# A change to a kernel

A Trainium2 kernel in Tile. Each change is traced through the code before it is run; then its result is given, and at the end why.

## The inputs

From the reference program:

~~~python
D_MODEL = 2048
BATCH = 1
SEQ = 256
DEPTH = 1
DEC_BATCH = 8
DEC_SEQ = 4
PAST_LEN = 2048
PAGE_SIZE = 128
RET_HEADS = 4
RET_DK = 128
RET_DV = 256
RET_CHUNK = 64
ROPE_BASE = 10000.0
GDN_HEADS = 8
GDN_DK = 128
GDN_DV = 128
GDN_CONV = 4
GDN_CHUNK = 64
GDN_QKV = GDN_HEADS * (2 * GDN_DK + GDN_DV)
GLA_HEADS = 4
GLA_DK = 128
GLA_DV = 256
GLA_LOWRANK = 16
GLA_GATE_NORM = 16.0
GLA_CHUNK = 16
N_BRANCH = 3
BRANCH_WIDTH = RET_HEADS * RET_DV
D_FF = -(-8 * D_MODEL // (3 * 256)) * 256
EPS = 1e-6
STATE_SCALE = 0.5
IN_SIZES = [RET_HEADS * RET_DK, RET_HEADS * RET_DK, RET_HEADS * RET_DV, RET_HEADS * RET_DV,
            GDN_QKV, GDN_HEADS, GDN_HEADS, GDN_HEADS * GDN_DV,
            GLA_HEADS * GLA_DK, GLA_HEADS * GLA_DK, GLA_HEADS * GLA_DV, GLA_LOWRANK, GLA_HEADS * GLA_DV,
            N_BRANCH * D_MODEL]
IN_OFFSETS = [sum(IN_SIZES[:i]) for i in range(1, len(IN_SIZES))]
D_IN = sum(IN_SIZES)
_drawn_inputs = setup_inputs
def setup_inputs(seed: int = 0) -> dict:
    key = jax.random.key(seed)
    ks = jax.random.split(key, 24)
    f32 = jnp.float32
    nrm = lambda k, shape, scale: jax.random.normal(k, shape, f32) * scale
    dt = jnp.exp(jax.random.uniform(ks[10], (DEPTH, GDN_HEADS), f32, math.log(1e-3), math.log(0.1)))
    return {
        "x_prompt": nrm(ks[0], (BATCH, SEQ, D_MODEL), 1.0),
        "x_sample": nrm(ks[1], (DEC_BATCH, DEC_SEQ, D_MODEL), 1.0),
        "state_ret": nrm(ks[2], (DEPTH, DEC_BATCH, RET_HEADS, RET_DK, RET_DV), STATE_SCALE),
        "state_gdn": nrm(ks[3], (DEPTH, DEC_BATCH, GDN_HEADS, GDN_DK, GDN_DV), STATE_SCALE),
        "state_gdn_conv": nrm(ks[4], (DEPTH, DEC_BATCH, GDN_CONV - 1, GDN_QKV), 1.0),
        "state_gla": nrm(ks[5], (DEPTH, DEC_BATCH, GLA_HEADS, GLA_DK, GLA_DV), STATE_SCALE),
        "norm_mix": 1.0 + nrm(ks[6], (DEPTH, D_MODEL), 0.02),
        "norm_ffn": 1.0 + nrm(ks[7], (DEPTH, D_MODEL), 0.02),
        "norm_final": 1.0 + nrm(ks[8], (D_MODEL,), 0.02),
        "w_in": nrm(ks[9], (DEPTH, D_MODEL, D_IN), D_MODEL ** -0.5),
        "b_merge": nrm(ks[11], (DEPTH, N_BRANCH * D_MODEL), 0.02),
        "gdn_conv_w": nrm(ks[12], (DEPTH, GDN_CONV, GDN_QKV), GDN_CONV ** -0.5),
        "gdn_a_log": jnp.log(jax.random.uniform(ks[13], (DEPTH, GDN_HEADS), f32, 1.0, 16.0)),
        "gdn_dt_bias": dt + jnp.log(-jnp.expm1(-dt)),
        "gdn_norm": 1.0 + nrm(ks[14], (DEPTH, GDN_DV), 0.02),
        "gla_w_up": nrm(ks[15], (DEPTH, GLA_LOWRANK, GLA_HEADS * GLA_DK), GLA_LOWRANK ** -0.5),
        "gla_b_up": nrm(ks[16], (DEPTH, GLA_HEADS * GLA_DK), 0.02),
        "gla_norm": 1.0 + nrm(ks[17], (DEPTH, GLA_DV), 0.02),
        "w_branch": nrm(ks[18], (DEPTH, N_BRANCH, BRANCH_WIDTH, D_MODEL), BRANCH_WIDTH ** -0.5),
        "w_o": nrm(ks[19], (DEPTH, D_MODEL, D_MODEL), D_MODEL ** -0.5),
        "w_gate_up": nrm(ks[20], (DEPTH, D_MODEL, 2 * D_FF), D_MODEL ** -0.5),
        "w_down": nrm(ks[21], (DEPTH, D_FF, D_MODEL), D_FF ** -0.5),
    }
def setup_inputs(seed=0):
    import zlib
    import numpy as np
    out = dict(_drawn_inputs(seed))
    spreads = {}
    factors = {'norm_ffn': 4.233,
     'norm_final': 2.853,
     'b_merge': 8.0,
     'gdn_norm': 8.0,
     'gla_b_up': 6.511,
     'gla_norm': 8.0}
    for name, (base, spread) in spreads.items():
        noise = np.random.default_rng([zlib.crc32(name.encode()), seed]).standard_normal(out[name].shape)
        drawn = base * np.exp(spread * noise) if base else spread * noise
        out[name] = jnp.asarray(drawn.astype(out[name].dtype))
    for name, factor in factors.items():
        out[name] = (out[name] * factor).astype(out[name].dtype)
    return out
~~~

## The kernel

This version passes the check below. Parts that the changes do not touch are left out, as marked.

~~~python
import math
from contextlib import ExitStack
import numpy as np
import concourse.bass as bass
import concourse.tile as tile
from concourse import mybir
from concourse._compat import with_exitstack
F32 = mybir.dt.float32
F32R = mybir.dt.float32r
I32 = mybir.dt.int32
AF = mybir.ActivationFunctionType
ALU = mybir.AluOpType
PSUM = bass.MemoryType.PSUM
DRAM = bass.MemoryType.DRAM
P = 128
D = 2048
NPR = 256
NB = 8
NT = 4
NS = NB * NT
T = NPR + NS
KT = D // P
EPS = 1e-6
FF = 5632
FFB = FF // P
PARTS = (24, 20)
WIDE = 512
CHUNK = 256
DK = 128
PAST = 2048
GROUPS = ((0, 128), (128, 128), (256, 32))
LEVELS = (1, 2, 4, 8, 16, 32, 64)
CW = 3 + NPR + NB * (3 + NT)
CO = CW - 3
CA = 320
R1 = 4
R2 = 6
EV = 9
O_RQ, O_RK, O_RV, O_RG = 0, 512, 1024, 2048
O_GQ, O_GK, O_GV = 3072, 4096, 5120
O_DA, O_DZ = 6144, 6160
O_LQ, O_LK, O_LV, O_LLR, O_LG = 7184, 7696, 8208, 9232, 9248
O_MG = 10272
RET_LG = [math.log1p(-(2.0 ** (-5.0 - h))) for h in range(4)]
MAT_NM, MAT_LV, MAT_N = 0, 1, 8
SM_NM, SM_RD, SM_N = 0, 32, 160
CC_KP, CC_KS, CC_N = 0, 8, 12
def shape_consts():
# ... lines 49 to 52 left out
    pos = np.concatenate([np.arange(NPR), PAST + np.tile(np.arange(NT), NB)]).astype(np.float32)
# ... lines 54 to 81 left out
    return {"c_rot": rot, "c_mats": mats, "c_decay": dec, "c_small": sm, "c_bmask": bm, "c_cols": cols, "c_qdec": qdec,
            "c_lv32": lv32, "c_eye8": np.tile(np.eye(8, dtype=np.float32).reshape(1, 64), (72, 1)),
            "c_ident": np.eye(P, dtype=np.float32)}
def blocks(t):
    return [t[:, k] for k in range(t.shape[1])]
class Trunk:
    def __init__(self, ctx, tc, ins, outs):
        self.ctx, self.tc, self.nc = ctx, tc, tc.nc
        self.i, self.o = ins, outs
        self.uid = 0
        self.active = []
        self.turn = 0
    def nm(self, s):
        self.uid += 1
        return f"{s}_{self.uid}"
    def pool(self, name, bufs=1, stack=None, **kw):
        return (stack or self.ctx).enter_context(self.tc.tile_pool(name=name, bufs=bufs, **kw))
    def t(self, pool, shape, tag, dt=F32, bufs=None):
        kw = {} if bufs is None else {"bufs": bufs}
        return pool.tile(list(shape), dt, tag=tag, name=self.nm(tag), **kw)
    def ps(self):
        return self.t(self.pm, (P, 512), "pm")
    def tr(self, out, in_):
        k = in_.shape[0]
        self.nc.tensor.transpose(out, in_, self.ident[:k, :k])
    def mm(self, out, lhsT, rhs, start=True, stop=True):
        self.nc.tensor.matmul(out, lhsT=lhsT, rhs=rhs, start=start, stop=stop)
    def act(self, out, in_, func, **kw):
        self.nc.scalar.activation(out, in_, func, **kw)
    def tt(self, out, a, b, op):
        self.nc.vector.tensor_tensor(out, a, b, op=op)
    def ts(self, out, a, s1, s2, op0, op1=None):
        if op1 is None:
            self.nc.vector.tensor_scalar(out, a, s1, None, op0=op0)
        else:
            self.nc.vector.tensor_scalar(out, a, s1, s2, op0=op0, op1=op1)
    def stt(self, out, a, s, b, op0, op1):
        self.nc.vector.scalar_tensor_tensor(out, a, s, b, op0=op0, op1=op1)
    def power(self, out, in_, e):
        c = {-0.5: self.c_mh}[e]
        n = in_.shape[0]
        self.nc.gpsimd.tensor_tensor(out, in_, c[:n].to_broadcast(list(in_.shape)), op=ALU.pow)
    def r1(self, n=P, w=T):
        return self.t(self.mx, (P, CA), "r1", bufs=R1)[:n, :w]
    def r2(self):
        return self.t(self.mx, (P, T), "r2", bufs=R2)
    def start(self, gen, rate, kind):
        self.active.append((gen, rate, kind))
    def pump(self, part=None):
        left = [rate if part is None or (k == 'gdn') == (part == 0) else 0 for _, rate, k in self.active]
        while any(left):
            for n, (gen, _, _) in enumerate(self.active):
                if left[n]:
                    left[n] -= 1
                    if next(gen, self) is self:
                        left[n] = 0
                        self.active[n] = (gen, 0, "")
        self.active = [a for a in self.active if a[1]]
    def split(self, hi, lo, src):
        self.nc.scalar.copy(hi, src)
        self.tt(lo, src, hi.bitcast(F32), ALU.subtract)
    def setup(self):
        nc, tc = self.nc, self.tc
        c = self.cp = self.pool("const")
        self.wp = self.pool("weights")
        self.xp = self.pool("xsplit")
        self.pd = self.pool("pdense", bufs=4, space=PSUM)
        self.pm = self.pool("pmix", bufs=4, space=PSUM)
# ... lines 150 to 162 left out
        XC = 256
# ... lines 164 to 183 left out
        for _ in range(8):
# ... lines 185 to 193 left out
        self.xh = self.t(self.xp, (P, KT, T), "xh", F32R)
        self.xl = self.t(self.xp, (P, KT, T), "xl", F32R)
# ... lines 196 to 213 left out
        for _ in range(2):
# ... lines 215 to 238 left out
        for n in range(4):
            cs = slice(n * 512, (n + 1) * 512)
            nc.gpsimd.tensor_scalar(out=one[:, n:n + 1], in0=self.xh[:, 10 + n, 0:1].bitcast(F32), scalar1=1.0, scalar2=1.0, op0=ALU.min, op1=ALU.max)
            for g in range(3):
                w = GROUPS[g][1]
                junk = self.t(x0, (P, 512), "junk", bufs=2)
                self.act(junk[:w], xa[:, g, cs] if g < 2 else xb[:, cs], AF.Square, scale=one[:w, n:n + 1], accum_out=ssq[:w, g, n:n + 1])
        pa = self.ps()
        self.tr(pa[:, :112], ra)
# ... lines 248 to 256 left out
        self.b_up = self.cols[:, P + 51:P + 55]
        self.rb = self.rowscale(c, self.rms(c, ssq, "rb"), "rb")
        st.close()
    def rms(self, pool, ssq, tag):
        s1 = self.t(pool, (P, 3), tag + "s", bufs=1)
        self.nc.vector.tensor_reduce(s1, ssq, axis=mybir.AxisListType.X, op=ALU.add)
        self.ts(s1, s1, 1.0 / D, EPS, ALU.mult, ALU.add)
        r = self.t(pool, (P, 3), tag + "r", bufs=1)
        self.power(r, s1, -0.5)
        return r
    def rowscale(self, pool, r, tag):
        pt = self.ps()
        for g, (t0, w) in enumerate(GROUPS):
            self.tr(pt[:, t0:t0 + w], r[:w, g:g + 1].to_broadcast([w, P]))
        out = self.t(pool, (P, T), tag)
        self.nc.vector.tensor_copy(out, pt[:, :T])
        return out
    def load(self, src, kn):
        raw = self.t(self.wp, (P, 4, CHUNK), "raw", bufs=4)
        with self.tc.high_priority():
            self.nc.sync.dma_start(out=raw[:, :kn], in_=src)
        return raw
    def wide(self, xh, xl, wv, kt, evict):
        acc, self.early = self.early or self.products4(xh, xl, wv, kt), None
        pool, tiles = acc
        for m in range(4):
            evict(m, tiles[m][:, :T])
        return pool
    def products4(self, xh, xl, wv, kt, steps=None):
        nc, tc = self.nc, self.tc
        pool, tag = ((self.pd, "pd"), (self.pm, "pm"))[self.turn]
        self.turn = 1 - self.turn
        acc = [self.t(pool, (P, 512), tag) for _ in range(4)]
        for k0 in range(0, kt, 2):
            raw = self.t(self.wp, (P, 2, WIDE), "raw", bufs=4)
            with tc.high_priority():
                nc.sync.dma_start(out=raw, in_=wv[:, k0:k0 + 2])
            for k in range(2):
                wh = self.t(self.wp, (P, WIDE), "wh", F32R, bufs=4)
                wl = self.t(self.wp, (P, WIDE), "wl", F32R, bufs=4)
                with tc.high_priority():
                    nc.scalar.copy(wh, raw[:, k])
                    self.tt(wl, raw[:, k], wh.bitcast(F32), ALU.subtract)
                kk = k0 + k
                for m in range(4):
                    ms = slice(m * P, (m + 1) * P)
                    o = acc[m][:, :T]
                    self.mm(o, wh[:, ms], xh[kk], kk == 0, False)
                    self.mm(o, wh[:, ms], xl[kk], False, False)
                    self.mm(o, wl[:, ms], xh[kk], False, kk == kt - 1)
            if steps is not None:
                next(steps)
        return (pool, tag), acc
    def dense(self, xh, xl, wv, kt, evict, perm=False):
        acc, self.early = self.early or self.products(xh, xl, wv, kt, perm), None
        for m in range(2):
            evict(m, acc[m][:, :T])
    def products(self, xh, xl, wv, kt, perm, steps=None, first=True):
        nc, tc = self.nc, self.tc
        acc = [self.t(self.pd, (P, 512), "pd") for _ in range(2)]
        k0 = 0
        while k0 < kt:
            kn = min(4, kt - k0)
            raw = self.ahead.pop(0) if self.ahead else self.load(wv[:, k0:k0 + kn], kn)
            for s in range(0, kn, 2):
                sn = min(2, kn - s)
                wh = self.t(self.wp, (P, 2, CHUNK), "wh", F32R, bufs=4)
                wl = self.t(self.wp, (P, 2, CHUNK), "wl", F32R, bufs=4)
                src = raw[:, s:s + sn]
                h, l = wh[:, :sn], wl[:, :sn]
                if perm:
                    src = src.rearrange("p k (h m two) -> p (k h) two m", two=2, h=2)
                    h, l = (z.rearrange("p k (h two m) -> p (k h) two m", two=2, h=2) for z in (h, l))
                with tc.high_priority() if first else ExitStack():
                    nc.scalar.copy(h, src)
                    self.tt(l, src, h.bitcast(F32), ALU.subtract)
                for k in range(sn):
                    kk = k0 + s + k
                    for m in range(2):
                        ms = slice(m * P, (m + 1) * P)
                        o = acc[m][:, :T]
                        self.mm(o, wh[:, k, ms], xh[kk], kk == 0, False)
                        self.mm(o, wh[:, k, ms], xl[kk], False, False)
                        self.mm(o, wl[:, k, ms], xh[kk], False, kk == kt - 1)
                    if sn == 2:
                        self.pump(k)
# ... lines 343 to 347 left out
        return acc
    def w_in(self, c0, n=CHUNK):
        return self.i["w_in"][0].rearrange("(k p) c -> p k c", p=P)[:, :, c0:c0 + n]
    def x_in(self, c0, evict, perm=False):
        self.dense(blocks(self.xh), blocks(self.xl), self.w_in(c0), KT, evict, perm)
    def gates(self):
        nc, c, m = self.nc, self.cp, self.gd
        gp = self.t(self.pd, (P, 512), "pd")
# ... lines 356 to 372 left out
        rb = self.rb
# ... lines 374 to 380 left out
    def gate_cols(self, z, bz):
# ... lines 382 to 385 left out
        self.act(bz, bz, AF.Tanh, scale=0.5)
# ... lines 387 to 389 left out
        self.act(e, e, AF.Exp, scale=-1.0)
# ... lines 391 to 424 left out
        for _ in range(8):
            yield
        pt = self.ps()
# ... lines 428 to 436 left out
        for _ in range(22):
            yield
        forget = []
        for pair in range(2):
# ... lines 441 to 444 left out
        for _, fe in forget:
            self.act(fe, fe, AF.Ln, bias=one)
        yield
        for pair, (fb, fe) in enumerate(forget):
# ... lines 449 to 452 left out
            yield
    def gdn_conv(self, pair, part):
        nc, m = self.nc, self.mx
        c0 = part * 1024 + pair * CHUNK
        b0 = c0 // P
        cat = self.t(self.gd, (P, 2, CA), "cat", bufs=2)
        nc.vector.memset(cat[:, :, 0:3], 0.0)
        srow = self.t(self.gd, (24, CHUNK), "srow", bufs=1)
        nc.sync.dma_start(out=srow, in_=self.i["state_gdn_conv"][0].rearrange("b r c -> (b r) c")[:, c0:c0 + CHUNK])
        smp = [cat[:, mm_, 3 + NPR:CW].rearrange("p (b r) -> p b r", r=7) for mm_ in range(2)]
        out = self.t(m, (P, 2, T), "ev", bufs=EV)
        def ev(mm_, pp):
            self.tt(cat[:, mm_, 3:3 + NPR], pp[:, :NPR], self.rb[:, :NPR], ALU.mult)
            self.tt(smp[mm_][:, :, 3:7], pp[:, NPR:].rearrange("p (b t) -> p b t", t=NT),
                    self.rb[:, NPR:].rearrange("p (b t) -> p b t", t=NT), ALU.mult)
        self.x_in(O_GQ + c0, ev)
        pt = self.ps()
        for mm_ in range(2):
# ... lines 471 to 473 left out
        for mm_ in range(2):
            wc = [self.cols[:, w * 24 + b0 + mm_:w * 24 + b0 + mm_ + 1] for w in range(4)]
            v, th = self.r1(w=CA), self.r1(w=CA)
            self.act(v[:, :CO], cat[:, mm_, 0:CO], AF.Copy, scale=wc[0])
            for w in range(1, 4):
                self.stt(v[:, :CO], cat[:, mm_, w:w + CO], wc[w], v[:, :CO], ALU.mult, ALU.add)
            self.act(th[:, :CO], v[:, :CO], AF.Tanh, scale=0.5)
            self.stt(out[:, mm_, :NPR], th[:, :NPR], 1.0, v[:, :NPR], ALU.add, ALU.mult)
            sv = [z[:, 3 + NPR:CW].rearrange("p (b r) -> p b r", r=7)[:, :, 0:NT] for z in (th, v)]
            self.stt(out[:, mm_, NPR:].rearrange("p (b t) -> p b t", t=NT), sv[0], 1.0, sv[1], ALU.add, ALU.mult)
        l3 = self.t(self.gd, (P, 2, 27), "l3", bufs=2)
        for mm_ in range(2):
            nc.vector.tensor_copy(l3[:, mm_].rearrange("p (b r) -> p b r", r=3),
                                  cat[:, mm_, NPR:NPR + 63].rearrange("p (b r) -> p b r", r=7)[:, :, 0:3])
        self.start(self.conv_state(l3, c0), 1, "conv")
        return out
    def conv_state(self, l3, c0):
        nc = self.nc
        yield
        yield
        pt = self.ps()
        ns = self.t(self.gd, (27, CHUNK), "ns", bufs=1)
        for mm_ in range(2):
            self.tr(pt[:27, mm_ * P:(mm_ + 1) * P], l3[:, mm_])
        nc.scalar.copy(ns, pt[:27, :CHUNK])
        nc.sync.dma_start(out=self.o["p_conv"][0, 0, :, c0:c0 + CHUNK], in_=ns[0:3])
        nc.sync.dma_start(out=self.o["s_conv"][0].rearrange("b r c -> (b r) c")[:, c0:c0 + CHUNK], in_=ns[3:27])
    def gated(self, n, c0):
        out = self.t(self.mx, (P, 2, T), "ev", bufs=EV)
        def ev(m, pp):
            th = self.r1()
            self.tt(out[:, m], pp, self.rb, ALU.mult)
            self.act(th, out[:, m], AF.Tanh, scale=0.5)
            self.stt(out[:, m], th, 1.0, out[:, m], ALU.add, ALU.mult)
        self.x_in(c0, ev)
        return out
    def finish(self, tr_ps, gate, gcol, n, blk):
        y = self.t(self.mx, (P, T), "yo", bufs=2)
        if gcol is None:
            self.tt(y, tr_ps[:, :T], gate, ALU.mult)
        else:
            self.stt(y, tr_ps[:, :T], gcol, gate, ALU.mult, ALU.mult)
        self.nc.sync.dma_start(out=self.ys[n, blk], in_=y)
    def gdn_mix(self, pair, qs, ks, vs, szs):
        nc, m = self.nc, self.gd
        gcol = self.gcol
        big = lambda tag, bufs, w=P: self.t(m, (P, P) if w == P else (NS, NS), tag if w == P else tag + "s", bufs=bufs if w == P else 2)
        hd = []
        for hh in range(2):
            h = 2 * pair + hh
            s0 = self.t(self.mx, (P, 1024), "s0", bufs=3).rearrange("p (b e) -> p b e", e=P)
            nc.sync.dma_start(out=s0, in_=self.i["state_gdn"][0, :, h].rearrange("b k e -> k b e"))
            sq = self.r2()
            nc.gpsimd.tensor_tensor(sq, qs[:, hh], qs[:, hh], op=ALU.mult)
            hd.append(dict(h=h, q=qs[:, hh], k=ks[:, hh], v=vs[:, hh], s0=s0, sq=sq))
        yield
        for z in hd:
            h, q, k, v = z["h"], z["q"], z["k"], z["v"]
            pk = self.ps()
            for g, (t0, w) in enumerate(GROUPS):
                self.tr(pk[:w, g * P:(g + 1) * P], k[:, t0:t0 + w])
                self.mm(pk[:w, 400 + g:401 + g], z["sq"][:, t0:t0 + w], self.ones[:, 0:1])
            n2 = self.t(m, (P, 2, 3), "n2", bufs=2)
            nc.vector.memset(n2, 1.0)
            kd = self.t(m, (P, 3, P), "kd", bufs=2)
            nv = self.t(m, (P, 3, P), "nv", bufs=2)
            for g, (t0, w) in enumerate(GROUPS):
                self.act(kd[:w, g], pk[:w, g * P:(g + 1) * P], AF.Square, accum_out=n2[:w, 1, g:g + 1])
            self.act(kd[:, 0:2], pk[:, 0:2 * P].rearrange("p (a b) -> p a b", b=P), AF.Copy)
# ... lines 543 to 551 left out
        for z in hd:
# ... lines 553 to 555 left out
            nbr, cj, nhn, kdc, f, f2 = (cc[:, y] for y in range(6))
            self.stt(nhn, n2[:, 1], -0.5, r[:, 1], ALU.mult, ALU.mult)
            self.stt(nbr, beta, -1.0, r[:, 1], ALU.mult, ALU.mult)
            self.tt(cj, nbr, r[:, 1], ALU.mult)
            self.tt(kdc, dk_, r[:, 1], ALU.mult)
            self.ts(f, r[:, 0], DK ** -0.5, None, ALU.mult)
            self.tt(f2, f, f, ALU.mult)
            pv = self.ps()
            for g, (t0, w) in enumerate(GROUPS):
                self.tr(pv[:w, g * P:(g + 1) * P], v[:, t0:t0 + w])
            for g, (t0, w) in enumerate(GROUPS):
                self.act(nv[:w, g], pv[:w, g * P:(g + 1) * P], AF.Copy, scale=nhn[:w, g:g + 1])
                self.act(kd[:w, g], kd[:w, g], AF.Copy, scale=kdc[:w, g:g + 1])
            z.update(nbr=nbr, cj=cj, f=f, f2=f2)
            yield
        wide = lambda tag, bufs=1: self.t(m, (P, 4, P), tag + "4", bufs=bufs)
        thin = lambda tag, bufs=1: self.t(m, (NS, 2, NS), tag + "2", bufs=bufs)
        bts, ats = (wide("bt"), thin("bt")), (wide("at"), thin("at"))
        for hh, z in enumerate(hd):
# ... lines 575 to 607 left out
        b8, u8 = (self.t(m, (72, 8, 8), tag) for tag in ("b8", "u8"))
        for dst, src in self.diag8(b8, "b", "bs"):
            nc.sync.dma_start(out=dst, in_=src)
        for _ in range(6):
# ... lines 612 to 626 left out
        for src, dst in self.diag8(u8, "u", "us"):
# ... lines 628 to 633 left out
        for _ in range(7):
# ... lines 635 to 661 left out
        pt = quad()
# ... lines 663 to 668 left out
        x64 = self.t(m, (P, 4, 64), "x64")
# ... lines 670 to 674 left out
        pt, pv = quad(), quad()
# ... lines 676 to 684 left out
        half = lambda pt: pt[:, :256].rearrange("p (a b) -> p a b", b=64)
        lo, hi = slice(0, 64), slice(64, P)
        pt = half(self.ps())
# ... lines 688 to 691 left out
        pt = half(self.ps())
# ... lines 693 to 697 left out
        for hh, z in enumerate(hd):
            for g in range(3):
                z["ch"][g]["u"] = us[0][:, 2 * g + hh] if g < 2 else us[1][:, hh]
        for gs in ((0, 2), (1,)):
# ... lines 702 to 715 left out
        gcol, k, s0 = self.gcol, z["k"], z["s0"]
# ... lines 717 to 760 left out
        self.act(yk, ov, AF.Copy, scale=fc[:w, 3:4])
# ... lines 762 to 770 left out
        for _ in range(2):
# ... lines 772 to 782 left out
    def stack_k(self, kd):
        k3 = self.t(self.mx, (3 * NS, P), "k3", F32R, bufs=2)
        self.nc.vector.tensor_copy(k3[0:NS], kd)
        self.nc.vector.tensor_copy(k3[NS:2 * NS], kd)
        self.tt(k3[2 * NS:3 * NS], kd, k3[0:NS].bitcast(F32), ALU.subtract)
        return k3
    def stack_v(self, v):
        e = v.shape[1]
        v3 = self.t(self.mx, (3 * NS, 256), "v3", F32R, bufs=2)[:, :e]
        self.nc.vector.tensor_copy(v3[0:NS], v)
        self.tt(v3[NS:2 * NS], v, v3[0:NS].bitcast(F32), ALU.subtract)
        self.nc.vector.tensor_copy(v3[2 * NS:3 * NS], v)
        return v3.bitcast(F32)
    def expand(self, v3, e, b0):
        n = 512 // e
        vx = self.t(self.mx, (3 * NS, 512), "vx", F32R, bufs=3)
        self.nc.gpsimd.tensor_tensor(vx.rearrange("p (b e) -> p b e", e=e), v3.unsqueeze(1).to_broadcast([3 * NS, n, e]),
                                     self.bmask[:, b0:b0 + n].unsqueeze(2).to_broadcast([3 * NS, n, e]), op=ALU.mult)
        return vx
    def diag8(self, t, wide, thin):
        res = []
        for name, nb, n, base in ((wide, 16, 4, 0), (thin, 4, 2, 64)):
            d = self.dg[name]
            x = d.shape[0] // nb
            v = d.rearrange("(b x) -> b x", b=nb)[:, :x - 8].rearrange("b (r y z) -> b r y z", r=8, y=n)
            for y in range(n):
                res.append((t[base + y * nb:base + (y + 1) * nb], v[:, :, y, 0:8]))
        return res
    def gdn_setup(self):
# ... lines 812 to 823 left out
        for z in range(2):
            t = self.t(self.gd, (P, NB * (2 * NS + NT)), "zkq", bufs=2)
            self.nc.vector.memset(t, 0.0)
            self.zkq.append(t)
    def gdn(self, pair):
        q = self.gdn_conv(pair, 0)
        k = self.gdn_conv(pair, 1)
        if pair == 0:
            self.gates()
        v = self.gdn_conv(pair, 2)
        sz = self.gated(2, O_DZ + pair * CHUNK)
        self.start(self.gdn_mix(pair, q, k, v, sz), 1, "gdn")
    def values(self, v):
        m, nc = self.mx, self.nc
        vt = self.t(self.wd, (P, 2, 256), "vt", bufs=2)
        vs = self.t(self.wd, (NS, 256), "vs", bufs=1)
        pt, p2 = self.ps(), self.ps()
        for e in range(2):
            for g in range(2):
                self.tr(pt[:, g * 256 + e * P:g * 256 + (e + 1) * P], v[:, e, g * P:(g + 1) * P])
            self.tr(p2[:NS, e * P:(e + 1) * P], v[:, e, NPR:])
        nc.scalar.copy(vt.rearrange("p g e -> p (g e)"), pt)
        nc.vector.tensor_copy(vs, p2[:NS, :256])
        return vt, vs
    def wide_head(self, h, st, st2, vt, vs, zq, kd, s0, state_out, p_out, decay, sg, gcols, n):
        nc, m = self.nc, self.wd
        def halves(b):
            sh = self.t(m, (P, 256), "sh", F32R, bufs=2)
            sl = self.t(m, (P, 256), "sl", F32R, bufs=4)
            src = s0[b // 4][:, b % 4]
            nc.scalar.copy(sh, src)
            nc.gpsimd.tensor_tensor(sl, src, sh.bitcast(F32), op=ALU.subtract)
            return sh, sl
        parts = [halves(b) for b in range(2)]
        yield
        po, p2 = self.ps(), self.ps()
        self.mm(po[:, 0:256], st[:, 0], vt[:, 0])
        self.mm(po[:, 256:512], st[:, 1], vt[:, 0], True, False)
        self.mm(po[:, 256:512], st[:, 2], vt[:, 1], False, True)
        for b in range(NB + 2):
            if b >= 2:
                self.mm(p2[:NS, 0:256], zq[:, b - 2, 0:NS], parts[b - 2][1], False, False)
            if b < NB - 1:
                self.mm(p2[:2 * NS, 0:256], zq[:, b], parts[b][0], b == 0, False)
            if b + 2 < NB:
                parts.append(halves(b + 2))
            if b % 2:
                yield
        self.mm(p2[:NS, 0:256], st2, vs, False, False)
        self.mm(p2[:2 * NS, 0:256], zq[:, NB - 1], parts[NB - 1][0], False, True)
        ql = self.r2()[:NS, :256]
        nc.scalar.copy(ql, p2[NS:2 * NS, 0:256])
        ys = []
        fc = self.t(m, (P, 3, 3), "fw", bufs=2)
        nc.vector.memset(fc, 1.0)
        outs = [po[:, 0:256], po[:, 256:512], p2[:NS, 0:256]]
        for g, (t0, w) in enumerate(GROUPS):
            yk = self.t(m, (P, 256), "ykw", bufs=3)[:w]
            if g < 2:
                self.act(yk, outs[g], AF.Square, accum_out=fc[:w, 0, g:g + 1])
                self.act(yk, outs[g], AF.Copy)
            else:
                self.tt(yk, outs[g], ql, ALU.add)
                self.act(ql, yk, AF.Square, accum_out=fc[:w, 0, g:g + 1])
            ys.append(yk)
        self.ts(fc[:, 1], fc[:, 0], 4.0 / 256, 4 * EPS, ALU.mult, ALU.add)
        self.power(fc[:, 2], fc[:, 1], -0.5)
        for g, (t0, w) in enumerate(GROUPS):
            self.act(ys[g], ys[g], AF.Copy, scale=fc[:w, 2, g:g + 1])
        yield
        pst = self.ps()
        self.mm(pst[:, :256], kd[:, 0], vt[:, 0], True, False)
        self.mm(pst[:, :256], kd[:, 1], vt[:, 1], False, True)
        sn = self.t(m, (P, 256), "snw", bufs=1)
        nc.scalar.copy(sn, pst[:, :256])
        for dst, src in p_out(sn):
            nc.sync.dma_start(out=dst, in_=src)
        yield
        yield
        for e in range(2):
            pt = self.ps()
            for g, (t0, w) in enumerate(GROUPS):
                self.tr(pt[:, t0:t0 + w], ys[g][:, e * P:(e + 1) * P])
            self.finish(pt, sg[:, e], None if gcols is None else gcols[:, e:e + 1], n, 2 * h + e)
        yield
        k3 = self.stack_k(kd[:NS, 2])
        v3 = self.stack_v(vs)
        yield
        vx = self.expand(v3, 256, 0)
        yield
        for z in range(2):
            for y in range(2):
                b0 = 4 * z + 2 * y
                pz = self.ps()
                self.mm(pz, k3, vx)
                if b0 < 6:
                    vx = self.expand(v3, 256, b0 + 2)
                for b2 in range(2):
                    b = 2 * y + b2
                    self.stt(s0[z][:, b], s0[z][:, b], decay(4 * z + b), pz[:, b2 * 256:(b2 + 1) * 256], ALU.mult, ALU.add)
                yield
            for dst, src in state_out(s0[z], slice(4 * z, 4 * z + 4)):
                nc.sync.dma_start(out=dst, in_=src)
    def wide_state(self, state_in):
        s0 = []
        for z in range(2):
            s = self.t(self.mx, (P, 1024), "s0", bufs=3).rearrange("p (b e) -> p b e", e=256)
            for dst, src in state_in(s, slice(4 * z, 4 * z + 4)):
                self.nc.sync.dma_start(out=dst, in_=src)
            s0.append(s)
        return s0
    def evict_scaled(self, c0, perm=False):
        out = self.t(self.mx, (P, 2, T), "ev", bufs=EV)
        def ev(m, pp):
            self.tt(out[:, m], pp, self.rb, ALU.mult)
        self.x_in(c0, ev, perm)
        return out
    def rotated(self, c0):
        out = self.t(self.mx, (P, 2, T), "ev", bufs=EV)
        def ev(m, pp):
            b = self.r1()
            self.tt(b[0:64], pp[64:128], self.rot[64:128, 1], ALU.mult)
            self.tt(b[64:128], pp[0:64], self.rot[0:64, 1], ALU.mult)
            self.tt(out[:, m], pp, self.rot[:, 0], ALU.mult)
            self.tt(out[:, m], out[:, m], b, ALU.add)
        self.x_in(c0, ev, perm=True)
        return out
    def spread(self, h, q, f):
        z = self.zq[h % 2]
        dg = z.rearrange("p (b r) -> p b r", r=2 * NS + NT)
        qf = self.t(self.wd, (P, NS), "qf", bufs=2)
        self.tt(qf, q[:, NPR:], f, ALU.mult)
        q4 = qf.rearrange("p (b t) -> p b t", t=NT)
        self.nc.vector.tensor_copy(dg[:, :, 0:NT], q4)
        self.tt(dg[:, :, NS:NS + NT], q4, dg[:, :, 0:NT].bitcast(F32), ALU.subtract)
        return z[:, :NB * 2 * NS].rearrange("p (b r) -> p b r", r=2 * NS)
    def wide_setup(self):
# ... lines 961 to 966 left out
        for z in range(2):
            t = self.t(w, (P, NB * (2 * NS + NT)), "zq", F32R, bufs=2)
            nc.vector.memset(t.bitcast(F32), 0.0)
            self.zq.append(t)
        for z in range(2):
            self.tt(self.rot[:, z], self.rot[:, z], self.rb, ALU.mult)
    def ret_head(self, h, q, k, v, sg):
        nc, m = self.nc, self.wd
        def perm(st_, hbm):
            hv = hbm.rearrange("b (k two) e -> two k b e", two=2)
            return [(st_[64 * z:64 * z + 64], hv[z]) for z in range(2)]
        def s_in(t, bs):
            return perm(t, self.i["state_ret"][0, bs, h])
        def s_out(t, bs):
            return [(b, a) for a, b in perm(t, self.o["s_ret"][0, bs, h])]
        def p_out(t):
            hv = self.o["p_ret"][0, 0, h].rearrange("(k two) e -> two k e", two=2)
            return [(hv[z], t[64 * z:64 * z + 64]) for z in range(2)]
        for _ in range(4):
            yield
        s0 = self.wide_state(s_in)
        rd = self.t(m, (P, 2, P), "decay", bufs=1)
        nc.sync.dma_start(out=rd, in_=self.i["c_decay"][:, 2 * h:2 * h + 2])
        yield
        pt = self.ps()
        self.mm(pt[:, 0:256], k[:, 0:P], q[:, 0:NPR])
        self.mm(pt[:, 256:384], k[:, P:NPR], q[:, P:NPR])
        self.mm(pt[:NS, 384:384 + NS], k[:, NPR:], q[:, NPR:])
        st = self.t(m, (P, 3, P), "st", bufs=2)
        self.tt(st[:, 0:2], pt[:, 0:256].rearrange("p (a b) -> p a b", b=P), rd, ALU.mult)
        self.tt(st[:, 2], pt[:, 256:384], rd[:, 0], ALU.mult)
        st2 = self.t(self.wd, (NS, NS), "st2", bufs=2)
        self.tt(st2, pt[:NS, 384:384 + NS], self.small[:, SM_RD + 32 * h:SM_RD + 32 * h + 32], ALU.mult)
        zq = self.spread(h, q, self.qdec[:, h])
        yield
        pk = self.ps()
        kd = self.t(m, (P, 3, P), "kdw", bufs=2)
        for g, (t0, w) in enumerate(GROUPS):
            self.tr(pk[:w, g * P:(g + 1) * P], k[:, t0:t0 + w])
        for g, (t0, w) in enumerate(GROUPS):
            cc = self.ccols[:, CC_KP + 2 * h + g:CC_KP + 2 * h + g + 1] if g < 2 else self.ccols[:NS, CC_KS + h:CC_KS + h + 1]
            self.act(kd[:w, g], pk[:w, g * P:(g + 1) * P], AF.Copy, scale=cc)
        yield
        vt, vs = self.values(v)
        yield
        g4 = float(math.exp(RET_LG[h] * NT))
        yield from self.wide_head(h, st, st2, vt, vs, zq, kd, s0, s_out, p_out, lambda b: g4, sg, None, 0)
    def ret(self, pair):
        q = self.rotated(O_RQ + pair * CHUNK)
        k = self.rotated(O_RK + pair * CHUNK)
        for hh in range(2):
            h = 2 * pair + hh
            v = self.evict_scaled(O_RV + h * 256)
            sg = self.gated(2, O_RG + h * 256)
            self.start(self.ret_head(h, q[:, hh], k[:, hh], v, sg), 1, "ret")
    def gla_logits(self, pair):
        b = self.t(self.mx, (P, 2, T), "ev", bufs=EV)
        e = self.t(self.mx, (P, 2, T), "ev", bufs=EV)
        wup = self.r2()[:16, :256]
        self.nc.sync.dma_start(out=wup, in_=self.i["gla_w_up"][0][:, pair * 256:(pair + 1) * 256])
        for hh in range(2):
            h = 2 * pair + hh
            pt = self.ps()
            bu = self.b_up[:, h:h + 1]
            self.mm(pt[:, :T], wup[:, hh * P:(hh + 1) * P], self.llr)
            self.act(e[:, hh], pt[:, :T], AF.Abs, bias=bu)
            self.ts(b[:, hh], pt[:, :T], bu, 0.0, ALU.add, ALU.min)
        self.act(e, e, AF.Exp, scale=-1.0)
        return b, e
    def gla_head(self, h, q, k, v, sg, b):
        nc, m = self.nc, self.wd
        G = 1.0 / 16.0
        mk = lambda n: self.mats[:, MAT_LV + n].bitcast(I32)
        for _ in range(2):
            yield
        st = self.t(m, (P, 3, P), "st", bufs=2)
        st2 = self.t(self.wd, (NS, NS), "st2", bufs=2)
        pt = self.ps()
        self.mm(pt[:, 0:P], k[:, 0:P], q[:, 0:P])
        self.mm(pt[:, P:2 * P], k[:, P:NPR], q[:, P:NPR])
        self.mm(pt[:NS, 2 * P:2 * P + NS], k[:, NPR:], q[:, NPR:])
        self.tt(st[:, 0:3:2], pt[:, 0:2 * P].rearrange("p (a b) -> p a b", b=P),
                self.ident.unsqueeze(1).to_broadcast([P, 2, P]), ALU.mult)
        self.tt(st2, pt[:NS, 2 * P:2 * P + NS], self.ident[:NS, :NS], ALU.mult)
        io = lambda a, bs_: a[0, bs_, h].rearrange("b k e -> k b e")
        s0 = self.wide_state(lambda t, bs_: [(t, io(self.i["state_gla"], bs_))])
        for n, s in enumerate(LEVELS + (128,)):
            yield
            W = T if s < NT else NPR
            d = self.r2()
            z = self.r2()
            v4 = lambda a: a[:, :W].rearrange("p (n two s) -> p n two s", two=2, s=s)
            b4, d4 = v4(b), v4(d)
            ref = b4[:, :, 0, s - 1:s].to_broadcast([P, W // (2 * s), s])
            nc.gpsimd.tensor_tensor(d4[:, :, 0], ref, b4[:, :, 0], op=ALU.subtract)
            nc.gpsimd.tensor_tensor(d4[:, :, 1], b4[:, :, 1], ref, op=ALU.subtract)
            self.act(d[:, :W], d[:, :W], AF.Exp, scale=G)
            self.tt(v4(z)[:, :, 0], v4(k)[:, :, 0], d4[:, :, 0], ALU.mult)
            self.tt(v4(z)[:, :, 1], v4(q)[:, :, 1], d4[:, :, 1], ALU.mult)
            yield
            pt = self.ps()
            if s == 128:
                self.mm(pt[:, 0:P], z[:, 0:P], z[:, P:NPR])
                nc.scalar.copy(st[:, 1], pt[:, 0:P])
                continue
            if s >= 32:
# ... lines 1073 to 1077 left out
                for a in range(n_):
                    ps_ = slice(2 * a * s, 2 * a * s + s)
                    nc.scalar.copy(st[ps_, 0:3:2, 2 * a * s + s:2 * a * s + 2 * s], pt[ps_, 0:2 * s].rearrange("p (a b) -> p a b", b=s))
                continue
            for g in range(2):
# ... lines 1083 to 1089 left out
        yield
        r4 = lambda a: a.rearrange("p (b t) -> p b t", t=NT)
        bs = r4(b[:, NPR:])
        dec = self.r2()
        eb = self.t(self.wd, (P, NS), "geb", bufs=2)
        self.act(eb, b[:, NPR:], AF.Exp, scale=G)
        zq = self.spread(h, q, eb)
        self.ts(dec[:, :NPR], b[:, :NPR], b[:, NPR - 1:NPR], None, ALU.subtract)
        self.tt(r4(dec[:, NPR:]), bs, bs[:, :, NT - 1:NT].to_broadcast([P, NB, NT]), ALU.subtract)
        self.act(dec, dec, AF.Exp, scale=-G)
        self.tt(dec, dec, k, ALU.mult)
        yield
        pk = self.ps()
        kd = self.t(m, (P, 3, P), "kdw", bufs=2)
        for g, (t0, w) in enumerate(GROUPS):
            self.tr(pk[:w, g * P:(g + 1) * P], dec[:, t0:t0 + w])
        nc.vector.tensor_copy(kd[:, 0:2], pk[:, 0:2 * P].rearrange("p (a b) -> p a b", b=P))
        nc.vector.tensor_copy(kd[:NS, 2], pk[:NS, 2 * P:3 * P])
        yield
        vt, vs = self.values(v)
        yield
        yield from self.wide_head(h, st, st2, vt, vs, zq, kd, s0,
                                  lambda t, bs_: [(io(self.o["s_gla"], bs_), t)],
                                  lambda t: [(self.o["p_gla"][0, 0, h], t)],
                                  lambda bb: eb[:, NT * bb + NT - 1:NT * bb + NT], sg, self.g_gla, 2)
    def gla(self, pair):
        b = self.t(self.mx, (P, 2, T), "ev", bufs=EV)
        self.nc.sync.dma_start(out=b, in_=self.fsum[pair])
        q = self.t(self.mx, (P, 2, T), "ev", bufs=EV)
        def evq(m, pp):
            self.stt(q[:, m], pp, DK ** -0.5, self.rb, ALU.mult, ALU.mult)
        self.x_in(O_LQ + pair * CHUNK, evq)
        k = self.evict_scaled(O_LK + pair * CHUNK)
        for hh in range(2):
            h = 2 * pair + hh
            v = self.evict_scaled(O_LV + h * 256)
            sg = self.gated(2, O_LG + h * 256)
            self.start(self.gla_head(h, q[:, hh], k[:, hh], v, sg, b[:, hh]), 1, "gla")
    def branch(self, n, order, emit=None):
        nc = self.nc
        wb = self.i["w_branch"][0, n].rearrange("(k p) c -> p k c", p=P)
        yh, yl = [], []
        for k in range(8):
            yr = self.t(self.bp, (P, T), "yr", bufs=2)
            nc.sync.dma_start(out=yr, in_=self.ys[n, k])
            h = self.t(self.bp, (P, T), "yh", F32R, bufs=8)
            l = self.t(self.bp, (P, T), "yl", F32R, bufs=8)
            self.split(h, l, yr)
            yh.append(h)
            yl.append(l)
        W = WIDE if n else CHUNK
        for j in range(D // W):
            th = [self.t(self.bp, (P, T), "bt", bufs=8) for _ in range(W // P)]
            def evg(m, pp):
                blk = n * KT + W // P * j + m
                self.tt(th[m], pp, self.rb, ALU.mult)
                self.act(th[m], th[m], AF.Tanh, scale=0.5, bias=self.hbm[:, blk:blk + 1])
            if n:
                self.wide(blocks(self.xh), blocks(self.xl), self.w_in(O_MG + n * D + j * W, W), KT, evg)
            else:
                self.x_in(O_MG + j * W, evg)
            def evb(m, pp):
                k = W // P * j + m
                self.stt(th[m], th[m], 1.0, pp, ALU.add, ALU.mult)
                if order == 0:
                    nc.sync.dma_start(out=self.accd[k], in_=th[m])
                elif order == 1:
                    a = self.t(self.bp, (P, T), "yr", bufs=2)
                    nc.sync.dma_start(out=a, in_=self.accd[k])
                    self.tt(self.acc[k], a, th[m], ALU.add)
                else:
                    self.tt(self.acc[k], self.acc[k], th[m], ALU.add)
                    emit(k, self.acc[k])
            (self.wide if n else self.dense)(yh, yl, wb[:, :, j * W:(j + 1) * W], 8, evb)
    def accs(self):
        return [self.t(self.ap, (P, T), "acc", bufs=KT) for _ in range(KT)]
    def merge_out(self, merged, bp):
        nc = self.nc
        self.x2 = self.accs()
        xh = self.t(self.xp, (P, KT, T), "xh", F32R)
        xl = self.t(self.xp, (P, KT, T), "xl", F32R)
        tot = self.t(bp, (P, T), "tot", bufs=1)
        wo = self.i["w_o"][0].rearrange("(k p) c -> p k c", p=P)
        for j in range(D // WIDE):
            def ev(m, pp):
                k = 4 * j + m
                xr = self.t(bp, (P, T), "xres", bufs=3)
                nc.sync.dma_start(out=xr, in_=self.xT[k])
                a = self.x2[k]
                self.tt(a, pp, xr, ALU.add)
                gc = self.g_ffn[:, k:k + 1]
                self.act(xh[:, k], a, AF.Copy, scale=gc)
                self.stt(xl[:, k], a, gc, xh[:, k].bitcast(F32), ALU.mult, ALU.subtract)
                if k == 0:
                    self.act(tot, a, AF.Square)
                else:
                    sq = self.t(bp, (P, T), "sqf", bufs=2)
                    self.act(sq, a, AF.Square)
                    self.tt(tot, tot, sq, ALU.add)
            self.wide([z[0] for z in merged], [z[1] for z in merged], wo[:, :, j * WIDE:(j + 1) * WIDE], KT, ev)
        self.xh, self.xl = xh, xl
        def norm():
            for _ in range(2):
                yield
            pt = self.ps()
            ssq = self.t(bp, (P, 3, 1), "ssq2", bufs=1)
            nc.vector.memset(ssq, 1.0)
            for g, (t0, w) in enumerate(GROUPS):
                self.mm(pt[:w, g:g + 1], tot[:, t0:t0 + w], self.ones[:, 0:1])
            nc.vector.tensor_copy(ssq[:, 0:2, 0], pt[:, 0:2])
            nc.vector.tensor_copy(ssq[:NS, 2], pt[:NS, 2:3])
            r = self.rms(bp, ssq, "rb")
            for _ in range(3):
                yield
            self.rb = self.rowscale(self.cp, r, "rb")
            while True:
                yield
        wg = self.i["w_gate_up"][0].rearrange("(k p) c -> p k c", p=P)
        self.early = self.products4(blocks(xh), blocks(xl), wg[:, :, 0:WIDE], KT, norm())
    def ffn(self, st):
        nc = self.nc
        fp = self.pool("ffn", stack=st, side="right")
        nfb = self.t(fp, (P, D), "nfb")
        nc.sync.dma_start(out=nfb, in_=self.i["norm_final"].rearrange("(o c) -> o c", o=1).to_broadcast([P, D]))
        xo = [self.t(fp, (w, D), f"xo{g}") for g, (t0, w) in enumerate(GROUPS)]
        NJ = D // WIDE
        ssq = self.t(fp, (P, 3, NJ), "ssq3")
# ... lines 1217 to 1220 left out
        for part in PARTS:
            ah, al = [], []
            for j in range(part // 4):
                c0 = (b0 + 4 * j) * P
                sg = self.t(fp, (P, 4, T), "sg", bufs=1)
                def evg(m, pp):
                    gx = self.t(fp, (P, T), "gx", bufs=2)
                    th = self.t(fp, (P, T), "th", bufs=2)
                    self.tt(gx, pp, self.rb, ALU.mult)
                    self.act(th, gx, AF.Tanh, scale=0.5)
                    self.stt(gx, th, 1.0, gx, ALU.add, ALU.mult)
                    self.tt(sg[:, m], gx, self.rb, ALU.mult)
                def evu(m, pp):
                    a = self.t(fp, (P, T), "au", bufs=2)
                    h = self.t(self.actp, (P, T), "ah", F32R, bufs=PARTS[0])
                    l = self.t(self.actp, (P, T), "al", F32R, bufs=PARTS[0])
                    self.tt(a, pp, sg[:, m], ALU.mult)
                    self.split(h, l, a)
                    ah.append(h)
                    al.append(l)
                self.wide(blocks(self.xh), blocks(self.xl), wg[:, :, c0:c0 + WIDE], KT, evg)
                self.wide(blocks(self.xh), blocks(self.xl), wg[:, :, FF + c0:FF + c0 + WIDE], KT, evu)
            for j in range(NJ):
                def evd(m, pp):
                    a = self.x2[4 * j + m]
                    self.stt(a, pp, 0.5, a, ALU.mult, ALU.add)
# ... lines 1247 to 1260 left out
        H = D // 2
# ... lines 1262 to 1273 left out
        self.mx = self.pool("mixers", stack=mst, side="right")
# ... lines 1275 to 1277 left out
        for f, pair in ((self.gdn, 0), (self.ret, 0), (self.gdn, 1), (self.ret, 1),
                        (self.gdn, 2), (self.gla, 0), (self.gdn, 3), (self.gla, 1)):
# ... lines 1280 to 1291 left out
        self.acc = self.accs()
# ... lines 1293 to 1296 left out
        def emit(k, a):
            hi, lo = merged[k]
            self.act(hi, a, AF.Copy, scale=0.5)
            self.stt(lo, a, 0.5, hi.bitcast(F32), ALU.mult, ALU.subtract)
# ... lines 1301 to 1308 left out
def hybrid_step(ctx: ExitStack, tc: tile.TileContext, ins, outs):
    Trunk(ctx, tc, ins, outs).run()
_INS = ["x_prompt", "x_sample", "state_ret", "state_gdn", "state_gdn_conv", "state_gla", "norm_mix", "norm_ffn",
        "norm_final", "w_in", "b_merge", "gdn_conv_w", "gdn_a_log", "gdn_dt_bias", "gdn_norm", "gla_w_up", "gla_b_up",
        "gla_norm", "w_branch", "w_o", "w_gate_up", "w_down"]
_OUTS = [("y_prompt", (1, 256, 2048)), ("y_sample", (8, 4, 2048)),
# ... lines 1315 to 1318 left out
def kernel(**inputs):
# ... lines 1320 to 1328 left out
    for name, a in given.items():
        arrays[f"in_{name}_dram"] = a
        ins[name] = nc.dram_tensor(f"in_{name}_dram", a.shape, _mybir.dt.from_np(a.dtype), kind="ExternalInput").ap()
    for i, (name, shape) in enumerate(_OUTS):
        outs[name] = nc.dram_tensor(f"out_{i}_dram", shape, _mybir.dt.float32, kind="ExternalOutput").ap()
# ... lines 1334 to 1338 left out
~~~

## The check

Each version is built for the chip and then run in the instruction-level simulator with its race detector on. The run must end, and the outputs must be finite and agree with the reference within bounds. A version can fail by a data race, a semaphore race, a deadlock, NaN or inf, wrong values, a read of memory that it has not written, or a refusal by the build. The simulator fills memory that was never written with NaN and refuses most reads of bytes that still belong to an earlier tile. Tile gives a tile its slot at its first write; tiles of one tag take their slots in the order in which the code first writes them, while other ready work may be reordered; a deadlock over slots is found when the kernel is built.

## Change 1, to the kernel above

~~~diff
--- before.py
+++ after.py
@@ -282,6 +282,38 @@
         for m in range(4):
             evict(m, tiles[m][:, :T])
         return pool
+    def halves(self, xh, xl, wv, kt, evict):
+        nc, tc = self.nc, self.tc
+        acc = [self.t(self.pd, (P, 512), "pd") for _ in range(4)]
+        for k0 in range(0, kt, 4):
+            raws = []
+            for z in (k0, k0 + 2):
+                raw = self.t(self.wp, (P, 2, WIDE), "raw", bufs=4)
+                with tc.high_priority():
+                    nc.sync.dma_start(out=raw, in_=wv[:, z:z + 2])
+                raws.append(raw)
+            for half in range(2):
+                for z, raw in enumerate(raws):
+                    wh = self.t(self.wp, (P, 2, CHUNK), "wh", F32R, bufs=4)
+                    wl = self.t(self.wp, (P, 2, CHUNK), "wl", F32R, bufs=4)
+                    src = raw[:, :, half * CHUNK:(half + 1) * CHUNK]
+                    with tc.high_priority():
+                        nc.scalar.copy(wh, src)
+                        self.tt(wl, src, wh.bitcast(F32), ALU.subtract)
+                    for k in range(2):
+                        kk = k0 + 2 * z + k
+                        for m in range(2):
+                            ms = slice(m * P, (m + 1) * P)
+                            o = acc[2 * half + m][:, :T]
+                            self.mm(o, wh[:, k, ms], xh[kk], kk == 0, False)
+                            self.mm(o, wh[:, k, ms], xl[kk], False, False)
+                            self.mm(o, wl[:, k, ms], xh[kk], False, kk == kt - 1)
+                        self.pump(k)
+                if k0 + 4 == kt:
+                    for m in range(2):
+                        evict(2 * half + m, acc[2 * half + m][:, :T])
+    def x_halves(self, c0, evict):
+        self.halves(blocks(self.xh), blocks(self.xl), self.w_in(c0, WIDE), KT, evict)
     def products4(self, xh, xl, wv, kt, steps=None):
         nc, tc = self.nc, self.tc
         pool, tag = ((self.pd, "pd"), (self.pm, "pm"))[self.turn]
@@ -507,6 +539,20 @@
             self.stt(out[:, m], th, 1.0, out[:, m], ALU.add, ALU.mult)
         self.x_in(c0, ev)
         return out
+    def two_heads(self, cv, cg):
+        vs = [self.t(self.mx, (P, 2, T), "ev", bufs=EV) for _ in range(2)]
+        def evv(m, pp):
+            self.tt(vs[m // 2][:, m % 2], pp, self.rb, ALU.mult)
+        self.x_halves(cv, evv)
+        gs = [self.t(self.mx, (P, 2, T), "ev", bufs=EV) for _ in range(2)]
+        def evg(m, pp):
+            out = gs[m // 2][:, m % 2]
+            th = self.r1()
+            self.tt(out, pp, self.rb, ALU.mult)
+            self.act(th, out, AF.Tanh, scale=0.5)
+            self.stt(out, th, 1.0, out, ALU.add, ALU.mult)
+        self.x_halves(cg, evg)
+        return vs, gs
     def finish(self, tr_ps, gate, gcol, n, blk):
         y = self.t(self.mx, (P, T), "yo", bufs=2)
         if gcol is None:
@@ -1014,11 +1060,9 @@
     def ret(self, pair):
         q = self.rotated(O_RQ + pair * CHUNK)
         k = self.rotated(O_RK + pair * CHUNK)
+        vs, gs = self.two_heads(O_RV + pair * WIDE, O_RG + pair * WIDE)
         for hh in range(2):
-            h = 2 * pair + hh
-            v = self.evict_scaled(O_RV + h * 256)
-            sg = self.gated(2, O_RG + h * 256)
-            self.start(self.ret_head(h, q[:, hh], k[:, hh], v, sg), 1, "ret")
+            self.start(self.ret_head(2 * pair + hh, q[:, hh], k[:, hh], vs[hh], gs[hh]), 1, "ret")
     def gla_logits(self, pair):
         b = self.t(self.mx, (P, 2, T), "ev", bufs=EV)
         e = self.t(self.mx, (P, 2, T), "ev", bufs=EV)
@@ -1120,11 +1164,9 @@
             self.stt(q[:, m], pp, DK ** -0.5, self.rb, ALU.mult, ALU.mult)
         self.x_in(O_LQ + pair * CHUNK, evq)
         k = self.evict_scaled(O_LK + pair * CHUNK)
+        vs, gs = self.two_heads(O_LV + pair * WIDE, O_LG + pair * WIDE)
         for hh in range(2):
-            h = 2 * pair + hh
-            v = self.evict_scaled(O_LV + h * 256)
-            sg = self.gated(2, O_LG + h * 256)
-            self.start(self.gla_head(h, q[:, hh], k[:, hh], v, sg, b[:, hh]), 1, "gla")
+            self.start(self.gla_head(2 * pair + hh, q[:, hh], k[:, hh], vs[hh], gs[hh], b[:, hh]), 1, "gla")
     def branch(self, n, order, emit=None):
         nc = self.nc
         wb = self.i["w_branch"][0, n].rearrange("(k p) c -> p k c", p=P)
@@ -1137,7 +1179,7 @@
             self.split(h, l, yr)
             yh.append(h)
             yl.append(l)
-        W = WIDE if n else CHUNK
+        W = WIDE
         for j in range(D // W):
             th = [self.t(self.bp, (P, T), "bt", bufs=8) for _ in range(W // P)]
             def evg(m, pp):
@@ -1147,7 +1189,7 @@
             if n:
                 self.wide(blocks(self.xh), blocks(self.xl), self.w_in(O_MG + n * D + j * W, W), KT, evg)
             else:
-                self.x_in(O_MG + j * W, evg)
+                self.x_halves(O_MG + j * W, evg)
             def evb(m, pp):
                 k = W // P * j + m
                 self.stt(th[m], th[m], 1.0, pp, ALU.add, ALU.mult)
@@ -1160,7 +1202,7 @@
                 else:
                     self.tt(self.acc[k], self.acc[k], th[m], ALU.add)
                     emit(k, self.acc[k])
-            (self.wide if n else self.dense)(yh, yl, wb[:, :, j * W:(j + 1) * W], 8, evb)
+            (self.wide if n else self.halves)(yh, yl, wb[:, :, j * W:(j + 1) * W], 8, evb)
     def accs(self):
         return [self.t(self.ap, (P, T), "acc", bufs=KT) for _ in range(KT)]
     def merge_out(self, merged, bp):
~~~

### Trace

1. Hunks in order.
- New `halves`: four "pd" accumulators. Tags "raw" (P,2,512), "wh"/"wl" (P,2,256), bufs 4 each. Four k-blocks per trip, two column halves, `self.pump(k)` after each k. It evicts a half on the last trip.
- New `x_halves`: wraps `halves` over `w_in(c0, WIDE)`.
- New `two_heads`: four "ev" tiles (EV=9), plus "r1" tiles in the gate eviction.
- `ret`: both value tiles, both gates, then both `start(self.ret_head(...))` calls.
- `gla`: the same for `gla_head`.
- `branch`: W becomes 512 for every n; n=0 goes through `halves` for gate and branch products.

2. Indices of `halves`, kt=16: k0=0 has z-blocks 0-1 and 2-3, and kk = k0 + 2*z + k gives 0,1,2,3. k0=4 gives 4..7, and k0=12 gives 12..15. `kk == 0` starts each of the four accumulators once, and `kk == kt - 1` stops each at kk=15. For kt=8 the trips are k0=0 and 4, and the last kk is 7. Each accumulator is a 512-column fp32 tile, one 2 KiB bank, so a start in one bank does not clear another's bits. Half 0 is evicted after its kk=15, while half 1 writes other banks. The arithmetic closes.

3. Do the weight tiles match? "raw" is 2*512 fp32 = 4 KiB, as is (4,256). "wh" is 2*256*4 = 2 KiB, as before. Both raws of a trip are live through both halves; with 4 slots the next trip's two can load. No growth in SBUF.

4. Is the column mapping right? For `ret`, cv = O_RV + pair*512. Half 0 is head 2*pair and half 1 is head 2*pair+1; `vs[m // 2][:, m % 2]` maps m=0,1 to the first and m=2,3 to the second. The old address, O_RV + h*256, is the same. Gates and GLA follow likewise. In `branch`, k = 4*j + m with j up to 3 ends at 15; "bt" has 8 slots for 4 tiles per j. For order 0 the DMA store simply holds them a little longer. No wrong index.

5. Pump rate: one `halves` over KT gives 4*2*2 calls of `pump(0)` and of `pump(1)`, 16 each per 512 columns, equal to two `dense` calls. The gdn generator therefore advances as before.

6. What moved is when head 0 starts. Before, `start` for head 0 stood between its gate and the next `evict_scaled`, so head 0 received 8+8 = 16 steps of `pump(1)` before head 1 existed. Now both starts are adjacent. In `pump`, the `for n, (gen, _, _)` loop advances both heads once per call of `pump(1)`, so head 0 step n is followed directly by head 1 step n.

7. Steps of `ret_head`: four bare yields; step 5 is `wide_state` and rd; 6 is scores and `spread`; 7 is kd; 8 is `values`; 9 is `parts = [halves(b) for b in range(2)]`; 10-14 are the b loop; 15 is squares, power and scaling; 16 is pst; 18 is `finish`; 19 is k3/v3; 21-24 are the state updates. With the old 16-step lead, head 0 was at step 24 when head 1 was at 8, so the wide parts never interleaved. Now they interleave completely.

8. Does "ev" suffice? Ret holds 6 beside gdn's 4, a tenth at the last gate, at the same pump count as before. The gla case needs 11, again as before at its last write, but head 0 then keeps its tiles longer into the next gdn. Whether gdn_mix ends early enough lies in left-out lines; that question stays open and the verdict does not rest on it.

9. Tag "s0", bufs=3. At step 5 head 0 writes h0a and h0b, then head 1 writes h1a and h1b: four tiles. Earlier gdn tiles can free their slots, leaving h0a, h0b, h1a resident. h1b needs one of these released. Could h0a go early? Its last accessors are the `stt` updates `s0[z][:, b]` at steps 21-22 and `state_out`. h0b goes later still, and h1a waits for head 1's own updates. Waiting for a release later in the code is not a fault by itself, since other ready work may go ahead; the old code did so beside gdn. The question is whether head 0 can reach its update without h1b.

10. Tag "sh", bufs=2, written by `nc.scalar.copy(sh, src)` from `s0[b // 4][:, b % 4]`. First-write order in the code is now:
- step 9: h0 b=0,1; h1 b=0,1
- step 10: h0 b=2,3; h1 b=2,3
- step 11: h0 b=4,5; h1 b=4,5
- step 12: h0 b=6,7; h1 b=6,7

Head 1's b=4 reads h1b. Head 0's b=6 tile is first written after it, by the order within a tag. So head 0's b=6,7 need h1b loaded.

11. Can head 0 update h0a without b=6,7? Its `p2` accumulates `zq[:, b]` times `parts[b][0]` for all eight b, so p2 is incomplete without them. `fc[:, 0, 2]` comes from p2, and `self.ts(fc[:, 1], fc[:, 0], ...)` and `self.power` each cover all three groups in one instruction. Thus the scaling of ys[0], ys[1] and ys[2] waits for p2. The first transpose in `finish` at step 18 reads scaled ys[0], so head 0's `pt` of tag "pm" cannot be first written. The update tile `pz = self.ps()` is also "pm" and later in the code, so it cannot be first written before that `pt`. The `stt` on h0a reads pz.

12. The ring is therefore: h1b waits for release of h0a; h0a waits for pz; pz comes after head 0's finish pt; that waits for scaled ys, power and p2; p2 waits for head 0's sh b=6; that comes after head 1's sh b=4; that reads h1b. A free "pm" slot does not break it, since tag order alone holds pz back. `products4` draws "pm" tiles only later. High priority does not change order inside a tag.

13. Does `gla_head` do the same? `wide_state` comes at step 3 and `wide_head` from step 23; both heads move in lockstep and the same ring exists. Further tightness: "vs" has bufs=1, "ykw" bufs=3, "snw" bufs=1, all sized for heads that do not overlap. Those alone need not close a cycle.

14. Ranking. The slot ring is met first, already in `ret(0)`, independent of unseen lines and of timing. Matmul arithmetic, indices and SBUF growth close clean, and the possible "ev" shortage would be the same kind of failure. Forecast: the build finds a deadlock over slots.

Verdict before the run: it deadlocks (chance of passing: 5 in 100).

### Result

The version deadlocked.

~~~text
DeadlockException: Deadlock detected!
Tile fw_1147_5551 (needed by I-5552, InstMemset from kernel.py::924) is waiting for a slot of tag 'fw' of pool 'wide' (bufs=2); all of that tag's slots are held by fw_646_3129, fw_651_3149.
Tile n2_1270_6129 (needed by I-6130, InstMemset from kernel.py::583) is waiting for a slot of tag 'n2' of pool 'gdn' (bufs=2); all of that tag's slots are held by n2_768_3705, n2_776_3744.
Tile u8_1332_6428 (needed by I-6547, InstTensorCopy from kernel.py::660) is waiting for a slot of tag 'u8' of pool 'gdn' (bufs=1); all of that tag's slots are held by u8_832_4012.
Tile x64_1407_6893 (needed by I-6894, InstMemset from kernel.py::717) is waiting for a slot of tag 'x64' of pool 'gdn' (bufs=1); all of that tag's slots are held by x64_909_4485.
Tile s0_549_2736 (needed by I-2737, InstDMACopy from kernel.py::978) is waiting for a slot of tag 's0' of pool 'mixers' (bufs=3); all of that tag's slots are held by s0_545_2725, s0_546_2728, s0_548_2733.
Tile decay_1051_5161 (needed by I-5162, InstDMACopy from kernel.py::1035) is waiting for a slot of tag 'decay' of pool 'wide' (bufs=1); all of that tag's slots are held by decay_1048_5153.
Tile vs_575_2846 (needed by I-2856, InstTensorCopy from kernel.py::892) is waiting for a slot of tag 'vs' of pool 'wide' (bufs=1); all of that tag's slots are held by vs_571_2834.
Tile srow_668_3227 (needed by I-3228, InstDMACopy from kernel.py::493) is waiting for a slot of tag 'srow' of pool 'gdn' (bufs=1); all of that tag's slots are held by srow_585_2889.
Tile cat_1028_5054 (needed by I-5055, InstMemset from kernel.py::491) is waiting for a slot of tag 'cat' of pool 'gdn' (bufs=2); all of that tag's slots are held by cat_584_2887, cat_667_3225.
Tile pm_625_3016 (needed by I-3018, InstMatmult from kernel.py::106) is waiting for a slot of tag 'pm' of pool 'pmix' (bufs=4); all of that tag's slots are held by pm_577_2848, pm_603_2945, pm_608_2959, pm_609_2960.
[cut]
~~~

## Trying a fix

Steps 6 and 9 to 12 found this ring. In the cut message, s0_549 (I-2737, line 978) is head 1's second state tile; s0_545 and s0_546 are head 0's and s0_548 head 1's first. The repair must restore the 16-step lead.

~~~diff
--- before.py
+++ after.py
@@ -540,5 +540,5 @@
         self.x_in(c0, ev)
         return out
-    def two_heads(self, cv, cg):
+    def two_heads(self, cv, cg, head, kind):
         vs = [self.t(self.mx, (P, 2, T), "ev", bufs=EV) for _ in range(2)]
         def evv(m, pp):
@@ -546,4 +546,5 @@
         self.x_halves(cv, evv)
         gs = [self.t(self.mx, (P, 2, T), "ev", bufs=EV) for _ in range(2)]
+        self.start(head(0, vs[0], gs[0]), 1, kind)
         def evg(m, pp):
             out = gs[m // 2][:, m % 2]
@@ -553,5 +554,5 @@
             self.stt(out, th, 1.0, out, ALU.add, ALU.mult)
         self.x_halves(cg, evg)
-        return vs, gs
+        self.start(head(1, vs[1], gs[1]), 1, kind)
     def finish(self, tr_ps, gate, gcol, n, blk):
         y = self.t(self.mx, (P, T), "yo", bufs=2)
@@ -1061,7 +1062,6 @@
         q = self.rotated(O_RQ + pair * CHUNK)
         k = self.rotated(O_RK + pair * CHUNK)
-        vs, gs = self.two_heads(O_RV + pair * WIDE, O_RG + pair * WIDE)
-        for hh in range(2):
-            self.start(self.ret_head(2 * pair + hh, q[:, hh], k[:, hh], vs[hh], gs[hh]), 1, "ret")
+        self.two_heads(O_RV + pair * WIDE, O_RG + pair * WIDE,
+                       lambda z, v, g: self.ret_head(2 * pair + z, q[:, z], k[:, z], v, g), "ret")
     def gla_logits(self, pair):
         b = self.t(self.mx, (P, 2, T), "ev", bufs=EV)
@@ -1165,7 +1165,6 @@
         self.x_in(O_LQ + pair * CHUNK, evq)
         k = self.evict_scaled(O_LK + pair * CHUNK)
-        vs, gs = self.two_heads(O_LV + pair * WIDE, O_LG + pair * WIDE)
-        for hh in range(2):
-            self.start(self.gla_head(2 * pair + hh, q[:, hh], k[:, hh], vs[hh], gs[hh], b[:, hh]), 1, "gla")
+        self.two_heads(O_LV + pair * WIDE, O_LG + pair * WIDE,
+                       lambda z, v, g: self.gla_head(2 * pair + z, q[:, z], k[:, z], v, g, b[:, z]), "gla")
     def branch(self, n, order, emit=None):
         nc = self.nc
~~~

Head 0 now starts before the gate product, whose 16 calls of pump(1) restore its lead and the old start points. In ret its update begins at step 21, as head 1 reaches step 5, and in both all of its "sh" tiles are first written before head 1's first, so the ring is gone in ret and gla. Retention's finish reads the gate at step 18, after its eviction at 14. The risks are the changed ev order, with 10 or 11 tiles over 9 slots, four pd accumulators at once, and hidden uses of early or ahead. A pass is likely. Chance of passing: 76 in 100.

The patched version passed the check.

The run confirms that starting head 0 before the gate product frees the build of the deadlock; the patched version was not run on a chip. The patch cures the fault. It gives up the lockstep of the two heads and keeps the 512-column loads. "must restore the 16-step lead" claims too much: a fourth "s0" slot would also open this ring, though no run here tried it. The hidden uses of `early` or `ahead` were guesses at left-out lines.

## Why change 1 failed

The deciding rule is stated with the check: the tiles of one tag are first written in the order in which the code writes them. A head can therefore be held by a tile of the other head that comes earlier in the code. Before the change, 16 calls of `pump(1)` lay between the two starts, so retention's head 0 had asked for all its "sh" tiles before head 1 asked for state.

On a chip. The build stops while the instructions are being ordered, so no program exists and nothing reaches a chip.

The trace in hindsight. The forecast was right. Steps 9 to 12 decided it and hold. Recounted, `wide_state` falls in call 5, `parts` in call 9, `finish` in call 18 and the updates in calls 21 to 24; for GLA `wide_head` begins in call 23, all as written. Step 13's "vs" does appear as a wait, but head 0's `stack_v` needs no "pm" tile, so it likely follows from the ring. Step 8 left "ev" open on omitted lines: the printed message lists no "ev" wait, though it is cut, and the patched version also asks for 11 around GLA and passed.

To carry over. When a change moves the start of one of two generators that share small tags, recount the calls between their starts, list each shared tag's first writes in the new interleaving, and check that the first can reach its releases without needing a tile of the second that itself waits for one of those releases.
